# A change to a kernel

A Trainium2 kernel in raw Bass. Each change is traced through the code before it is run; then its result is given, and at the end why.

## The inputs

From the reference program:

~~~python
D_MODEL = 2048
BATCH = 1
SEQ = 512
DEPTH = 1
CHUNK = 64
WINDOW = 128
WIN_CHUNKS = WINDOW // CHUNK
HEAD_DIM = 64
ATTN_WIDTH = D_MODEL // 2
N_Q_HEADS = ATTN_WIDTH // HEAD_DIM
N_KV_HEADS = 2
Q_PER_KV = N_Q_HEADS // N_KV_HEADS
KV_WIDTH = N_KV_HEADS * HEAD_DIM
POOL_WIDTH = D_MODEL - ATTN_WIDTH
POOL_WINDOWS = (2, 4, 8, 16)
N_POOL_GROUPS = len(POOL_WINDOWS)
POOL_GROUP = POOL_WIDTH // N_POOL_GROUPS
MIX_WIDTH = ATTN_WIDTH + POOL_WIDTH
MIX_IN = ATTN_WIDTH + 2 * KV_WIDTH + POOL_WIDTH
N_MEM = 256
X_HEADS = 4
X_HEAD_DIM = 128
X_WIDTH = X_HEADS * X_HEAD_DIM
N_GROUPS = 4
EXPERTS_PER_GROUP = 8
N_EXPERTS = N_GROUPS * EXPERTS_PER_GROUP
TOP_K = 2
D_FF_EXPERT = D_MODEL // 4
MOE_BLOCK = 128
EPS = 1e-6
NEG_INF = -1e30
kernel_name = "hybrid_swa_pool_memxattn_hmoe"
_drawn_inputs = setup_inputs
def setup_inputs(seed: int = 0) -> dict:
    key = jax.random.key(seed)
    ks = jax.random.split(key, 25)
    f32 = jnp.float32
    nrm = lambda k, shape, scale: jax.random.normal(k, shape, f32) * scale
    gain = lambda k, shape: 1.0 + 0.02 * jax.random.normal(k, shape, f32)
    L = DEPTH
    return {
        "x": nrm(ks[0], (BATCH, SEQ, D_MODEL), 1.0),
        "mem": nrm(ks[1], (BATCH, N_MEM, D_MODEL), 1.0),
        "mix_norm_g": gain(ks[2], (L, D_MODEL)),
        "w_in": nrm(ks[3], (L, D_MODEL, MIX_IN), D_MODEL ** -0.5),
        "q_norm_g": gain(ks[4], (L, HEAD_DIM)),
        "k_norm_g": gain(ks[5], (L, HEAD_DIM)),
        "sink_logits": nrm(ks[6], (L, N_Q_HEADS), 0.5),
        "pool_w": nrm(ks[7], (L, N_POOL_GROUPS, POOL_GROUP, POOL_GROUP), POOL_GROUP ** -0.5),
        "pool_scale": gain(ks[8], (L, POOL_WIDTH)),
        "w_out": nrm(ks[9], (L, MIX_WIDTH, D_MODEL), MIX_WIDTH ** -0.5),
        "xattn_norm_g": gain(ks[10], (L, D_MODEL)),
        "mem_norm_g": gain(ks[11], (L, D_MODEL)),
        "xq_w": nrm(ks[12], (L, D_MODEL, X_WIDTH), D_MODEL ** -0.5),
        "xkv_w": nrm(ks[13], (L, D_MODEL, 2 * X_WIDTH), D_MODEL ** -0.5),
        "xq_norm_g": gain(ks[14], (L, X_HEAD_DIM)),
        "xk_norm_g": gain(ks[15], (L, X_HEAD_DIM)),
        "xo_w": nrm(ks[16], (L, X_WIDTH, D_MODEL), X_WIDTH ** -0.5),
        "ffn_norm_g": gain(ks[17], (L, D_MODEL)),
        "router_group_w": nrm(ks[18], (L, D_MODEL, N_GROUPS), D_MODEL ** -0.5),
        "router_group_b": nrm(ks[19], (L, N_GROUPS), 0.01),
        "router_expert_w": nrm(ks[20], (L, N_GROUPS, D_MODEL, EXPERTS_PER_GROUP), D_MODEL ** -0.5),
        "router_expert_b": nrm(ks[21], (L, N_GROUPS, EXPERTS_PER_GROUP), 0.01),
        "expert_w_gate": nrm(ks[22], (L, N_EXPERTS, D_MODEL, D_FF_EXPERT), D_MODEL ** -0.5),
        "expert_w_up": nrm(ks[23], (L, N_EXPERTS, D_MODEL, D_FF_EXPERT), D_MODEL ** -0.5),
        "expert_w_down": nrm(ks[24], (L, N_EXPERTS, D_FF_EXPERT, D_MODEL), D_FF_EXPERT ** -0.5),
    }
def setup_inputs(seed=0):
    import zlib
    import numpy as np
    out = dict(_drawn_inputs(seed))
    spreads = {}
    factors = {'mix_norm_g': 2.712,
     'q_norm_g': 6.319,
     'k_norm_g': 8.0,
     'sink_logits': 3.421,
     'xattn_norm_g': 8.0,
     'mem_norm_g': 5.878,
     'xq_norm_g': 5.533,
     'xk_norm_g': 8.0,
     'router_group_b': 32.384,
     'router_expert_b': 47.192,
     'ffn_norm_g': 8.0}
    for name, (base, spread) in spreads.items():
        noise = np.random.default_rng([zlib.crc32(name.encode()), seed]).standard_normal(out[name].shape)
        drawn = base * np.exp(spread * noise) if base else spread * noise
        out[name] = jnp.asarray(drawn.astype(out[name].dtype))
    for name, factor in factors.items():
        out[name] = (out[name] * factor).astype(out[name].dtype)
    return out
~~~

## The kernel

This version passes the check below. Parts that the changes do not touch are left out, as marked.

~~~python
from contextlib import ExitStack
import concourse.bass as bass
from concourse import mybir
P = 128
F32 = mybir.dt.float32
I32 = mybir.dt.int32
F32R = mybir.dt.float32r
ALU = mybir.AluOpType
ACT = mybir.ActivationFunctionType
AX = mybir.AxisListType.X
ds = bass.ds
D = 2048
S = 512
NT = S // P
KD = D // P
# ... lines 16 to 20 left out
NCT = 18
# ... lines 22 to 27 left out
NE = NG * EPG
FF = 512
KF = FF // P
EPS = 1e-6
NEG = -1e30
SLOTS = 64
MORE = -(-S // SLOTS) - 1
NOVER = 2 * ((2 * S // (SLOTS + 1) + 1) // 2)
NBLK = NE + NOVER
TCOL = NBLK + 2
ABSENT = 1024
ROUND = 1.5 * 2.0 ** 29
CHK = 2048
TURN_BANKS = (2, 3, 6, 7)
POOL_BANKS = (4, 6, 7)
SCORE_BANKS = (0, 2, 1, 3)
LAST_BANKS = (6, 2, 6, 2, 4, 6, 2, 4)
NSLOT = 12
# ... lines 46 to 56 stand in the diff
        def sem(name):
            return ctx.enter_context(nc.semaphore(name))
        with ExitStack() as shared:
            shared.enter_context(nc.sbuf_tensor("slots_0_1", [P, 2 * CHK], F32))
            in_hi = shared.enter_context(nc.sbuf_tensor("w_in_high", [P, 2, KD // 2, P], F32R))
            in_lo = shared.enter_context(nc.sbuf_tensor("w_in_low", [P, 2, KD // 2, P], F32R))
            att_lo = shared.enter_context(nc.sbuf_tensor("attention_low", [P, KD // 2, S], F32R))
            w_hi = shared.enter_context(nc.sbuf_tensor("weight_high", [P, 4, 2, 512], F32R))
            w_lo = shared.enter_context(nc.sbuf_tensor("weight_low", [P, 4, 2, 512], F32R))
            top = shared.enter_context(nc.sbuf_tensor("slots_10_11", [P, 2, CHK], F32R))
        with ExitStack() as shared:
            shared.enter_context(nc.sbuf_tensor("slots_0_to_3", [P, 4 * CHK], F32))
# ... lines 69 to 73 left out
        ring = sb("weight_ring", [P, NSLOT * CHK])
# ... lines 75 to 77 left out
        with nc.sbuf_tensor("mix_high", [P, KD, S], F32R) as mix_hi:
# ... lines 79 to 82 left out
        H = sb("transposed_acts", [P, KD, S])
        with ExitStack() as shared:
# ... lines 85 to 87 left out
            spread = shared.enter_context(nc.sbuf_tensor("spread", [P, S], F32R))
            shared.enter_context(nc.sbuf_tensor("ramp_of_tokens", [P, S], F32))
            last_spread = shared.enter_context(nc.sbuf_tensor("last_spread", [P, S], F32R))
        with nc.sbuf_tensor("pool_low", [P, KD // 2, S], F32R) as pool_lo:
            pass
        PB = sb("proj_buffer", [P, NCT * S])
# ... lines 94 to 123 left out
        def slot(s):
            return ring[:, s * CHK:(s + 1) * CHK]
        hs = PB[:, 0:2 * D].rearrange("p (b d) -> p b d", b=2)
        proj = PB[:, :].rearrange("p (c s) -> p c s", s=S)
        qx = PB[:, 4096:6144].rearrange("p (h s) -> p h s", s=S)
        SX = PB[:, 6144:8192].rearrange("p (b n) -> p b n", b=2)
        wr = PB[:, 8192:8192 + KD * NCOL].rearrange("p (k c) -> p k c", c=NCOL)
        tri = PB[:, 8768:8896]
        tokf = PB[:, 8960:8960 + TCOL]
        gate = PB[:, 9024:9024 + TCOL]
        meta = PB[0:1, 9088:9088 + NOVER + 1].bitcast(I32)
        first_row = PB[0:1, 8768:8768 + 2 * SLOTS].bitcast(I32)
        ids = PB[0:NBLK, 9112:9112 + SLOTS].bitcast(I32)
        tramp = PB[:, 6656:7168]
        L = vx[:, :, :].rearrange("p m n -> p (m n)")[:, 512:512 + NT * (NG + 1) * EPG].rearrange("p (t c) -> p t c", t=NT)
        LT = [vx[:, 1, 256 + j * P:256 + (j + 1) * P] for j in range(2)]
        guT = ps[:, 1, :].rearrange("p (f n) -> p f n", n=P)
        whole = PB[:, 4096:5120].rearrange("p (b n) -> p b n", b=2)
        unused = PB[:, 5120:7168]
        vB = PB[:, 4096:5120].rearrange("p (e t c) -> p e t c", e=2, t=NT)
# ... lines 144 to 149 stand in the diff
        gu = PB[:, 8192:8192 + FF]
        last_act_t = PB[:, 8704:8704 + KF * SLOTS]
        scr = ring[:, NA * CHK:NSLOT * CHK]
        memx = scr[:, 0:4096].rearrange("p (t d) -> p t d", t=2)
        memT = scr[:, 4096:8192].rearrange("p (k m) -> p k m", m=NM)
        mem_hi = pool_lo[:, :, :].rearrange("p k s -> p (k s)").rearrange("p (k m) -> p k m", m=NM)
        mem_lo = w_hi[:, :, :, :].rearrange("p r k n -> p (r k n)").rearrange("p (k m) -> p k m", m=NM)
        kv_hi = [att_lo[:, :, :].rearrange("p k s -> p (k s)")[:, j * CHK:(j + 1) * CHK].rearrange("p (k n) -> p k n", n=XW)
                 for j in range(2)]
        kv_lo = [v_.rearrange("p (k n) -> p k n", n=XW) for v_ in
                 (w_lo[:, :, :, :].rearrange("p r k n -> p (r k n)")[:, CHK:2 * CHK], top[:, 0, :], top[:, 1, :])]
# ... lines 161 to 174 left out
        a_raw = scr[:, 12288:16384].rearrange("p (k s) -> p k s", s=S)
        dist = PB[:, 5120:5120 + WIN]
        mask = PB[:, 5376:5376 + WIN]
        def quarter(n, first, last):
            return ring[:, (4 + 2 * n) * CHK + first:(4 + 2 * n) * CHK + last]
        xo_raw = [quarter(n, CUT * 512, (CUT + XH) * 512).rearrange("p (c n) -> p c n", n=512) for n in range(4)]
        qn = quarter(0, 3584, 4096).rearrange("p (h n) -> p h n", n=XD)
        PTX = [quarter(1, 3584, 4096), quarter(2, 3584, 4096)]
        junk = quarter(3, 3584, 4096)
        G_MIX, G_XAT, G_MEM, G_FFN = 0, KD, 2 * KD, 3 * KD
        G_POOL = 4 * KD
        G_Q, G_K, G_XQ, G_XK = (G_POOL + POOLT + j for j in range(4))
# ... lines 187 to 192 stand in the diff
        gain_in = sem("gain_in")
        small_in = sem("small_in")
        consts = sem("consts")
        eps_set = sem("eps_set")
# ... lines 197 to 205 left out
        h_turned = sem("h_turned")
# ... lines 207 to 298 left out
        ids_ready = sem("ids_ready")
        first_rows = [sem("first_block_rows"), sem("second_block_rows")]
        block_rows = sem("block_rows")
        ids_stored = sem("ids_stored")
        pair_ids_in = sem("pair_ids_in")
        gu_copied = sem("gu_copied")
        gu_turned = sem("gu_turned")
        sil_ready = sem("sil_ready")
        act_ready = sem("act_ready")
# ... lines 308 to 329 left out
        for half in range(2):
# ... lines 331 to 337 left out
        for n, ct in enumerate([8] + list(range(8)) + list(range(9, NCT))):
# ... lines 339 to 343 left out
        for n in range(4):
            for at, c in enumerate(OUT_ORDER):
                early.append(((at + 1) % 4, w_out_v[:, 4 * c:4 * c + 4, n * 512:(n + 1) * 512], 512))
# ... lines 347 to 349 left out
        SEQ_XO = len(early)
        UE = SEQ_XO - 1
        loads_before = []
        for n, (s, _, _) in enumerate(early):
            loads_before.append(sum(1 for m in range(n) if early[m][0] == s))
        before_xo = [sum(1 for e in early if e[0] == s) for s in range(NSLOT)]
        early_loads = [n + (s in (4, 6, 8, 10)) for s, n in enumerate(before_xo)]
        def wait_past(eng, semaphore, value):
            if not isinstance(value, int) or value > 0:
# ... lines 359 to 361 left out
        def chunk_landed(eng, n):
            eng.wait_ge(landed[early[n][0]], 16 * (loads_before[n] + 1))
        def xo_landed(eng, n):
            eng.wait_ge(landed[4 + 2 * n], 16 * early_loads[4 + 2 * n])
        rq = {}
        def carve(spec):
            at = 4096
            for name, shape in spec:
# ... lines 370 to 372 left out
                v = PB[:, at:at + n]
# ... lines 374 to 378 left out
                at += n
            assert at <= 8192, at
        carve([("m1", (NT, NG + 1)), ("m2", (NT, NG + 1)), ("cand", (NT * (NG + 1), EPG)), ("ti", (NT, NG + 1)),
# ... lines 382 to 385 left out
               ("inside", (NT, NE)), ("beyond", (NT, NE)), ("place", (NT, NE)), ("sel", (2, NT, NE)), ("at", (2, NT)),
# ... lines 387 to 395 left out
        def expert_unit(e, u):
            if u < 4:
                return (gate_v, up_v)[u % 2][ds(e, 1), :, u // 2, :].rearrange("e p m -> p (e m)")
            return down_v[ds(e, 1), :, u - 4, :].rearrange("e p m -> p (e m)")
        LAST_UNITS = [(e, u) for e in (NE - 2, NE - 1) for u in range(4)]
        LAST_UNITS += [(e, 4 + half) for half in range(2) for e in (NE - 2, NE - 1)]
        last_down_v = expert_w_down[0].rearrange("e (p f) n -> e p f n", f=KF)
        def part_of(i):
            return i % NT, i // NT
        def unit_slot(u):
            return (4, 0, 2, 6, 8, 10)[u]
        def unit(u):
            return ring[:, unit_slot(u) * CHK:(unit_slot(u) + 2) * CHK]
        grow = PB[0:NGR, 8192:8192 + P]
        @block.sync
        def _(sp):
            for t in range(2):
                sp.dma_start(memx[:, t, :], mem[0, t * P:(t + 1) * P, :]).then_inc(mem_in[t], 16)
            for r0, v in ((G_FFN, ffn_norm_g), (G_POOL, pool_scale)):
                sp.dma_start(grow[r0:r0 + v.shape[1] // P, :], v[0].rearrange("(k p) -> k p", p=P)).then_inc(gain_in, 16)
            for r0, v in ((G_Q, q_norm_g), (G_K, k_norm_g)):
                sp.dma_start(grow[r0:r0 + 1, 0:P].rearrange("a (c n) -> a c n", c=2),
                             v[0:1, :].unsqueeze(1).broadcast_to([1, 2, HD])).then_inc(gain_in, 16)
            sp.wait_ge(gain_in, 16 * 9)
            for n, (s, src, width) in enumerate(early):
                for t in {2: (0, 1), 3: (2,), 4: (3,)}.get(n, ()):
                    sp.dma_start(X[:, t, :], x[0, t * P:(t + 1) * P, :]).then_inc(x_in[t], 16)
                if n == SEQ_OUT + 1:
                    sp.wait_ge(halves_used, HALVES_IN)
                if n == SEQ_OUT + 3:
                    for t in range(NT):
                        sp.dma_start(X[:, t, :], x[0, t * P:(t + 1) * P, :]).then_inc(x_again, 16)
                last = [m for m in range(n) if early[m][0] == s]
                if last:
                    sp.wait_ge(used, last[-1] + 1)
                sp.dma_start(slot(s).rearrange("p (k n) -> p k n", n=width), src).then_inc(landed[s], 16)
            sp.wait_ge(halves_used, HALVES_IN + 32)
            for n in range(4):
                sp.dma_start(xo_raw[n], xo_v[:, :, n * 512:(n + 1) * 512]).then_inc(landed[4 + 2 * n], 16)
            for u in (1, 2, 0, 3, 4, 5):
                if u == 1:
                    sp.wait_ge(used, SEQ_XQ + 2)
                if u == 2:
                    sp.wait_ge(xq_done, NT)
                if u in (0, 3, 4, 5):
                    quarters_done = (0, 3, 4, 5).index(u) + 1
                    sp.wait_ge(o_done, 24 + quarters_done)
# ... lines 443 to 448 stand in the diff
                n = buf.shape[1]
                sp.dma_start(buf, expert_unit(0, 3)[:, at:at + n]).then_inc(first_up_in, 16)
                at += n
            def load_units(e, b, which):
                for u in which:
                    sp.wait_ge(used, b * 6 + (UE - 6 + u + 1))
# ... lines 455 to 471 stand in the diff
                    s = unit_slot(k % 6)
                    sp.wait_ge(used, (NE - 2) * 6 + (UE - 6 + k + 1))
                    if u >= 4:
                        rows = KF if k < 11 else 2
                        cols = unit(k % 6).rearrange("p (f n) -> p f n", n=1024)
                        of_half = slice((u - 4) * 1024, (u - 3) * 1024)
                        sp.dma_start(cols[:, 0:rows, :], last_down_v[e, :, 0:rows, of_half]).then_inc(landed[s], 16)
                        if k == 11:
                            sp.dma_start(cols[:, 2:KF, :], last_down_v[e, :, 2:KF, of_half]).then_inc(last_rows_in, 16)
                    elif k not in (6, 7):
                        sp.dma_start(unit(k % 6), expert_unit(e, u)).then_inc(landed[s], 16)
                    elif k == 7:
                        for piece in range(2):
                            for side in range(2):
                                part = slice(piece * CHK, (piece + 1) * CHK)
                                sp.dma_start(unit(side)[:, part], expert_unit(e, 2 + side)[:, part]
                                             ).then_inc(landed[unit_slot(side)] if piece == 0 else last_pieces_in[side], 16)
            with sp.If(more > 0):
                with sp.Fori(NE - 2, NE) as b:
                    load_expert(b, b)
                with sp.Fori(0, NOVER) as j:
                    e = sp.value_load(meta[0:1, ds(j, 1)], min_val=0, max_val=NE - 1)
                    load_expert(e, j + NE)
            for i in range(2 * NT):
                t, side = part_of(i)
                sp.wait_ge(sum_ready, i + 1)
                sp.dma_start(out[0, t * P:(t + 1) * P, side * 1024:(side + 1) * 1024],
                             X[:, t, side * 1024:(side + 1) * 1024]).then_inc(stored, 16)
            sp.wait_ge(stored, 16 * 2 * NT)
        @block.gpsimd
        def _(pool):
# ... lines 503 to 530 left out
            for i in range(6):
                part = (slice(4 * (i // 2) + 4, 4 * (i // 2) + 8), slice(i % 2 * P, (i % 2 + 1) * P))
# ... lines 533 to 542 left out
            pool.wait_ge(used, 8)
# ... lines 544 to 556 left out
            for h in range(NH):
                slope = 2.0 ** (-8.0 * (head_at(h) + 1) / NH)
                for at, n, col in WINDOW[h % 2]:
                    part = bias[:, h, at:at + n]
# ... lines 561 to 592 left out
            pool.wait_ge(used, SEQ_POOL + 1)
            link(g.memset(tri, 1.0))
            g.affine_select(out=tri, in_=tri, compare_op=ALU.is_gt, fill=0.0, base=0,
                            pattern=[[1, P]], channel_multiplier=-1).then_inc(tri_ready, 1)
            for grp in range(NG):
                pool.dma_start(wr[:, :, grp * EPG:(grp + 1) * EPG],
                               router_expert_w[0, grp].rearrange("(p k) e -> p k e", k=KD)).then_inc(router_in, 16)
# ... lines 600 to 633 stand in the diff
            with pool.If(more > 0):
                with pool.Fori(NE // 2, NBLK // 2) as it:
                    pair_columns(it)
        @block.scalar
        def _(act):
# ... lines 639 to 669 left out
            def memory_high(b, t):
                act.wait_ge(hT_ready, 4 * t + b + 1)
                part = (slice(4 * b, 4 * b + 4), slice(t * P, (t + 1) * P))
                a.activation(mem_hi[:, part[0], part[1]], memT[:, part[0], part[1]], ACT.Copy).then_inc(mem_hi_ready, 1)
            def kv_high(j):
                n = KV_CUT[j]
                chunk_landed(act, n)
                if j < 2:
                    act.wait_ge(h_turned, 8)
                else:
                    act.wait_ge(used, KV_CUT[j - 2] + 1)
# ... lines 681 to 692 left out
            def tile_high(v, half):
                s = v // 2 % 2
                if half == 0:
                    act.wait_ge(landed[s], 16 * (loads_before[SEQ_K + v // 2] + 1))
# ... lines 697 to 716 left out
            act.wait_ge(used, 4)
# ... lines 718 to 730 left out
            act.wait_ge(used, 4)
# ... lines 732 to 746 left out
            act.wait_ge(used, 8)
# ... lines 748 to 761 left out
            a.activation(vTp[:, CHUNK:CHUNK + S], ps[:, 5, :], ACT.Copy).then_inc(v_copied, 1)
# ... lines 763 to 794 left out
            def pool_high(m):
                if m < 7:
                    act.wait_ge(pool_done, m + 1)
                else:
                    act.wait_ge(used, SEQ_POOL + 1)
# ... lines 800 to 877 left out
            def scaled_rows(t):
                act.wait_ge(rstd_done, 10 + t + 1)
                if t < 2:
                    act.wait_ge(h_turned, 40)
                else:
                    act.wait_ge(h_turned, 4 * (t + 9))
# ... lines 884 to 928 left out
            def gate_act(b, units=4):
                act.wait_ge(used, b * 6 + (UE + units))
                a.activation(gu.rearrange("q (f p) -> q f p", p=P), ps[:, 0, :].rearrange("q (p f) -> q f p", f=KF),
# ... lines 932 to 936 left out
            def down_act(b, par, high=y_hi, units=6):
                act.wait_ge(used, b * 6 + (UE + units))
                for side in range(2):
                    rows = slice(side * SLOTS, (side + 1) * SLOTS)
                    a.activation(high[par * SLOTS:(par + 1) * SLOTS, 2 * side:2 * side + 2, :], ps[rows, 4:6, :], ACT.Copy,
                                 scale=gate[rows, ds(b, 1)]).then_inc(y_act, 1)
            def block_act(b, par):
                gate_act(b)
                down_act(b, par)
# ... lines 946 to 955 stand in the diff
            block_act(0, 0)
            block_act(1, 1)
            more = act.value_load(meta[0:1, NOVER:NOVER + 1], min_val=0, max_val=NOVER)
            with act.Fori(1, NE // 2 - 1) as it:
                b = it * 2
                block_act(b, 0)
                block_act(b + 1, 1)
            with act.If(more < 1):
                gate_act(NE - 2)
                gate_act(NE - 1, units=2)
                for d, (e, u) in enumerate(LAST_UNITS[8:]):
                    par, half = e - (NE - 2), u - 4
                    act.wait_ge(last_down, d + 1)
                    for side in range(2):
                        rows = slice(side * SLOTS, (side + 1) * SLOTS)
                        a.activation(last_hi[par * SLOTS:(par + 1) * SLOTS, 2 * half + side, :], ps[rows, 4 * (1 - par) + half, :],
                                     ACT.Copy, scale=gate[rows, e:e + 1]).then_inc(y_act, 1)
            with act.If(more > 0):
                with act.Fori(NE // 2 - 1, NBLK // 2) as it:
                    b = it * 2
# ... lines 976 to 978 left out
        def _(dve):
# ... lines 980 to 995 left out
            def turned(T, dstT, at, gcol):
                for b in range(4):
                    dve.wait_ge(h_turned, T * 4 + b + 1)
                    v.tensor_tensor(dstT[:, 4 * b:4 * b + 4, at:at + P],
# ... lines 1000 to 1006 left out
            for t in range(2):
                for b in range(4):
                    if t == 0 and b == 1:
                        scale_front(1, memx[:, 1, :])
                    dve.wait_ge(h_turned, t * 4 + b + 1)
# ... lines 1012 to 1015 left out
            def kv_low(j):
                n = KV_CUT[j]
                for half in range(2):
                    dve.wait_ge(kv_hi_ready, 2 * j + half + 1)
                    part = slice(2 * half, 2 * half + 2)
                    v.tensor_tensor(kv_lo[n % 3][:, part, :], chunk(n, XW)[:, part, :], kv_hi[j % 2][:, part, :].bitcast(F32),
                                    ALU.subtract).then_inc(kv_lo_ready, 1)
            def rows_turned(t, first=0, last=4):
                for b in range(first, last):
                    i = 4 * t + b
                    dve.wait_ge(h_turned, (t + 2) * 4 + b + 1)
# ... lines 1027 to 1074 left out
            def normed_keys():
# ... lines 1076 to 1087 left out
                for g in range(2):
                    v.tensor_copy(kdup[(1 - g) * HD:(2 - g) * HD, g, CHUNK:CHUNK + S],
                                  kdup[g * HD:(g + 1) * HD, g, CHUNK:CHUNK + S]).then_inc(k_ready, 1)
# ... lines 1091 to 1214 left out
            def scale_rows(t):
# ... lines 1216 to 1220 left out
                if t >= 2:
                    dve.wait_ge(h_turned, 4 * T - 4)
# ... lines 1223 to 1271 left out
            def router_turned(t, part):
                for m in part:
                    b = (m + 2) % 4
                    dve.wait_ge(h_turned, (10 + t) * 4 + m + 1)
# ... lines 1276 to 1391 left out
            v.tensor_scalar(first_row, ps[0:1, 4, 0:2 * SLOTS], float(ABSENT), float(S - 1), ALU.add, ALU.min).then_inc(first_ids, 1)
# ... lines 1393 to 1396 left out
            link(v.tensor_reduce(r["at"], r["sel"], AX, ALU.add))
            link(v.tensor_scalar(r["bkn"], r["at"], -(SLOTS / 2 - 0.5), ROUND, ALU.add, ALU.add))
            link(v.tensor_scalar(r["bk"], r["bkn"], -ROUND, None, ALU.add))
            link(v.tensor_tensor(r["row"], r["at"], r["bk"], ALU.subtract))
# ... lines 1401 to 1409 left out
            link(v.reciprocal(r["gg"], r["gsum"]))
            dve.wait_ge(texp_done, 1)
            link(v.tensor_scalar(r["w"][:, 1], r["et"], 1.0, None, ALU.add))
            dve.wait_ge(tokens_done, 1)
# ... lines 1414 to 1419 stand in the diff
            v.tensor_tensor(r["Bw"], r["one"], wide(r["w"].rearrange("p k t -> p (k t)").unsqueeze(2), P, 2 * NT, TCOL),
                            ALU.mult).then_inc(gates_onehot, 1)
            link(v.tensor_tensor(r["ec"], wide(r["upto"].unsqueeze(1), P, NOVER, NE),
                                 wide(io64[:, 0:NOVER].unsqueeze(2), P, NOVER, NE), ALU.is_le))
# ... lines 1424 to 1430 left out
            def add_part_of(i, bank, done, signal):
                t, side = part_of(i)
                dve.wait_ge(part_done, done)
# ... lines 1434 to 1443 left out
            def y_rest(b, par, side, high, low):
                rows = slice(side * SLOTS, (side + 1) * SLOTS)
                dve.wait_ge(y_act, b * 2 + (side + 1))
                v.scalar_tensor_tensor(out=low[par * SLOTS:(par + 1) * SLOTS, 2 * side:2 * side + 2, :], in0=ps[rows, 4:6, :],
                                       scalar=gate[rows, ds(b, 1)],
                                       in1=high[par * SLOTS:(par + 1) * SLOTS, 2 * side:2 * side + 2, :].bitcast(F32),
                                       op0=ALU.mult, op1=ALU.subtract).then_inc(y_dve, 1)
            def block_dve(b, par, pair):
                if par == 0 and pair is not None:
                    add_parts(pair * 8 - 8, 0)
                gated(b)
                if par == 0 and pair is not None:
                    add_parts(pair * 8 - 8, 1)
                if par == 1:
                    v.tensor_scalar(spread[:, :], tramp, tokf[:, ds(b - 1, 1)], None, ALU.is_equal).then_inc(spread_ready, 1)
                for side in range(2):
                    y_rest(b, par, side, y_hi, y_lo)
            def last_blocks():
# ... lines 1462 to 1470 left out
                gated(b + 1, last_act_t)
                part_before(7)
                def last_rest(d):
                    e, u = LAST_UNITS[8 + d]
                    par, half = e - (NE - 2), u - 4
                    mine = slice(par * SLOTS, (par + 1) * SLOTS)
                    for side in range(2):
                        rows = slice(side * SLOTS, (side + 1) * SLOTS)
                        dve.wait_ge(y_act, 2 * NE - 4 + 2 * d + side + 1)
                        v.scalar_tensor_tensor(out=last_lo[mine, 2 * half + side, :], in0=ps[rows, 4 * (1 - par) + half, :],
# ... lines 1481 to 1496 left out
            more = dve.value_load(meta[0:1, NOVER:NOVER + 1], min_val=0, max_val=NOVER)
            with dve.Fori(1, NE // 2 - 1) as it:
                b = it * 2
                block_dve(b, 0, it)
                block_dve(b + 1, 1, it)
            with dve.If(more < 1):
                last_blocks()
            with dve.If(more > 0):
                with dve.Fori(NE // 2 - 1, NBLK // 2) as it:
                    b = it * 2
                    block_dve(b, 0, it)
                    block_dve(b + 1, 1, it)
                for half in range(2):
                    add_parts(4 * NBLK - 8, half, last=True)
        @block.tensor
        def _(pe):
            mm, turn = nc.tensor.matmul, nc.tensor.transpose
            def keep_busy(n):
                for _ in range(n):
# ... lines 1516 to 1519 left out
            turn(ps[:, 7, 0:NGR], PB[0:NGR, 8192:8192 + P], ident[0:NGR, 0:NGR]).then_inc(gain_turned, 1)
            def turn_tile(T, rows, first):
                pe.wait_ge(front_scaled, T + 1)
                for b in range(4):
# ... lines 1524 to 1527 left out
                    ins.then_inc(h_turned, 1)
            def memory_keys(c):
# ... lines 1530 to 1549 left out
                ins.then_inc(used, 1)
            def memory_values(c):
# ... lines 1552 to 1566 left out
                ins.then_inc(used, 1)
# ... lines 1568 to 1590 left out
            def col_tile(n, bank, between=None, at=3):
                for half in range(2):
                    pe.wait_ge(w_hi_ready, n * 2 + (half + 1))
                    pe.wait_ge(w_lo_ready, n * 2 + (half + 1))
                    for kk in range(KD // 2):
                        k = half * (KD // 2) + kk
                        high_k = mix_hi[:, k, :].rearrange("p (t n) -> p t n", n=P)
                        for part, (w_, h_) in enumerate(((in_hi, high_k), (in_hi, h_lo[:, :, k, :]), (in_lo, high_k))):
                            ins = mm(ps[:, bank, :].rearrange("p (t n) -> p t n", n=P), w_[:, half, kk, :], h_, start=(k == 0 and part == 0),
                                     stop=(k == KD - 1 and part == 2))
                            if half == 1 and kk == 0 and part == 0:
                                ins.then_inc(used, 1)
# ... lines 1603 to 1685 left out
            for m in range(8):
# ... lines 1687 to 1694 left out
                ins.then_inc(pool_done if m < 7 else used, 1)
# ... lines 1696 to 1700 left out
            def out_products(n, t, u):
# ... lines 1702 to 1705 left out
                for kk in range(2):
# ... lines 1707 to 1710 left out
                    for part, (m_, w_) in enumerate(((high_k, w_hi), (high_k, w_lo), (low, w_hi))):
                        ins = mm(ps[:, 4 * (n % 2) + t, :], m_, w_[:, r, kk, :],
                                 start=(u % 8 == 0 and kk == 0 and part == 0), stop=(u % 8 == 7 and kk == 1 and part == 2))
                        if half == 1 and t == 0 and kk == 0 and part == 0:
                            ins.then_inc(used, 1)
                return ins
            def turn_scaled(t):
                T = 6 + t
                pe.wait_ge(rows_scaled, t + 1)
                for b in range(4):
# ... lines 1721 to 1723 left out
                    ins.then_inc(h_turned, 1)
# ... lines 1725 to 1747 left out
            def queries(t):
# ... lines 1749 to 1751 left out
                for c in range(4):
# ... lines 1753 to 1762 left out
                    if t == NT - 1 and c < 3:
                        ins.then_inc(used, 1)
# ... lines 1765 to 1805 left out
            def cross_out(t):
                pe.wait_ge(oT_ready, t + 1)
                for n in range(4):
# ... lines 1809 to 1818 left out
                    ins = mm(ps[:, n % 2, :], H[:, CUT, part], xo_raw[n][:, CUT, :], start=False, stop=True)
                    ins.then_inc(o_done, 1)
            def turn_router(t, summed, part):
                pe.wait_ge(qx_ready, XH)
                pe.wait_ge(oT_ready, min(summed + 1, NT))
                for m in part:
# ... lines 1825 to 1831 left out
                    ins.then_inc(h_turned, 1)
            def logits(t, part):
# ... lines 1834 to 1836 left out
                for m in part:
                    b = (m + 2) % 4
                    pe.wait_ge(hT_ready, (10 + t) * 4 + m + 1)
                    for j in range(4):
                        k, side = 4 * b + j, j % 2
                        ins = mm(ps[side * SLOTS:side * SLOTS + NCOL, 5, t * P:(t + 1) * P], wr[:, k, :], H[:, k, t * P:(t + 1) * P],
# ... lines 1843 to 1916 left out
            pe.wait_ge(gates_onehot, 1)
            for n in range(2 * NT):
                ins = mm(ps[0:SLOTS, 5, 0:TCOL], P_r[:, n, :].bitcast(F32), rq["Bw"][:, n, :], start=(n == 0),
                         stop=(n == 2 * NT - 1))
# ... lines 1921 to 1936 stand in the diff
                return unit(u).rearrange("p (k n) -> p k n", n=FF)[:, kk, :]
            def spread_matmuls(i, bank, onehot, high, low, start=True, stop=True):
                t, side = part_of(i)
                for y in (high, low):
                    for n in range(2):
                        ins = mm(ps[:, bank + n, :], onehot[:, t * P:(t + 1) * P], y[:, 2 * side + n, :],
                                 start=(start and y is high), stop=(stop and y is low))
# ... lines 1944 to 1952 left out
            def last_pair(blocks):
                pe.wait_ge(y_dve, 2 * blocks)
                pe.wait_ge(spread_ready, blocks // 2)
                for half in range(2):
# ... lines 1957 to 1963 stand in the diff
                for c in range(2):
                    if c == 1 and between is not None:
                        between()
                    for kk in range(8):
                        k = 8 * c + kk
                        for side in range(2):
                            e, u = b, 2 * c + side
                            if place is not None:
# ... lines 1972 to 1976 left out
                            ins = mm(ps[side * SLOTS:(side + 1) * SLOTS, 0, :], xsT[:, k, par * SLOTS:(par + 1) * SLOTS],
                                     gate_up_weights(e, u, kk), start=(k == 0), stop=(k == KD - 1), skip_group_check=True)
                            if isinstance(b, int) and b == 0 and c == 0 and kk == 3:
                                ins.then_inc(first_used, 1)
                            if kk == 7:
                                ins.then_inc(used, 1)
            def turn_gu(b):
                pe.wait_ge(gu_copied, b + 1)
                for f in range(KF):
                    ins = turn(guT[:, f, :], gu[:, f * P:(f + 1) * P], ident[:, :])
                ins.then_inc(gu_turned, 1)
            def down(b, place=None):
                pe.wait_ge(act_ready, b + 1)
                wait_past(pe, y_dve, b * 2)
                for f in range(KF):
                    e, u = b, 4 + f // 2
                    if place is not None:
# ... lines 1994 to 1996 left out
                    w = unit(u)[:, f % 2 * D:(f % 2 + 1) * D]
                    for n in (0, 2, 1, 3):
                        half = slice(n // 2 * SLOTS, (n // 2 + 1) * SLOTS)
                        ins = mm(ps[half, 4 + n % 2, :], act_t[:, f * SLOTS:(f + 1) * SLOTS],
                                 w[:, n * 512:(n + 1) * 512], start=(f == 0), stop=(f == KF - 1), skip_group_check=True)
                    if f % 2 == 1:
                        ins.then_inc(used, 1)
            def block_pe(b, par, pair):
                gate_up(b, par)
                if par == 1:
                    turn_gu(b)
                    if pair is not None:
                        pe.wait_ge(part_added, pair * 8)
                behind = par == 0 and pair is not None
# ... lines 2011 to 2014 left out
                if par == 0:
# ... lines 2016 to 2019 left out
            def last_blocks():
# ... lines 2021 to 2041 left out
                def last_down_of(d):
                    e, u = LAST_UNITS[8 + d]
                    par, half = e - (NE - 2), u - 4
                    at = (8 + d) % 6
                    x = (act_t, last_act_t)[par]
                    for f in range(KF):
                        if f == 0:
                            expert_landed(NE - 1, at)
                        if d == 3 and f == 2:
                            pe.wait_ge(last_rows_in, 16)
                        w = unit(at)[:, f * 1024:(f + 1) * 1024]
                        for side in range(2):
                            ins = mm(ps[side * SLOTS:(side + 1) * SLOTS, 4 * (1 - par) + half, :], x[:, f * SLOTS:(f + 1) * SLOTS],
                                     w[:, side * 512:(side + 1) * 512], start=(f == 0), stop=(f == KF - 1),
                                     skip_group_check=True)
                    ins.then_inc(last_down, 1)
                def last_part(i):
                    freed = {2: 1, 3: 2, 5: 3, 6: 4, 7: 5}.get(i)
                    if freed is not None:
# ... lines 2061 to 2120 left out
~~~

## The check

Each version is built for the chip and then run in the instruction-level simulator with its race detector on. The run must end, and the outputs must be finite and agree with the reference within bounds. A version can fail by a data race, a semaphore race, a deadlock, NaN or inf, wrong values, a read of memory that it has not written, or a refusal by the build. The simulator fills memory that was never written with NaN and refuses most reads of bytes that still belong to an earlier tile.

## Change 1, to the kernel above

~~~diff
--- before.py
+++ after.py
@@ -46,11 +46,12 @@
 NA = 4
 NCOL = NG + NE
 CUT = 3
+BY_ACT, BY_DVE = 24, 14
 def hybrid_block(nc, x, mem, mix_norm_g, w_in, q_norm_g, k_norm_g, sink_logits, pool_w, pool_scale,
                  w_out, xattn_norm_g, mem_norm_g, xq_w, xkv_w, xq_norm_g, xk_norm_g, xo_w, ffn_norm_g,
                  router_group_w, router_group_b, router_expert_w, router_expert_b,
                  expert_w_gate, expert_w_up, expert_w_down, out):
-    ids_dram = nc.dram_tensor("block_ids", (NBLK // 2, 2 * SLOTS), I32, kind="Internal").ap()
+    ids_dram = nc.dram_tensor("block_ids", (NBLK // 2 + 1, 2 * SLOTS), I32, kind="Internal").ap()
     with ExitStack() as ctx:
         def sb(name, shape, dt=F32):
             return ctx.enter_context(nc.sbuf_tensor(name, shape, dt))
@@ -144,6 +145,7 @@
         spare = PB[:, 4096:6144].rearrange("p (t n) -> p t n", n=512)
         Hf = H[:, :, :].rearrange("p k s -> p (k s)")
         xsT = PB[:, 0:KD * P].rearrange("p (k n) -> p k n", n=P)
+        second_gate = PB[:, 2048:4096]
         first_up = [PB[:, 4096:6144], kx[:, :, :].rearrange("p h n -> p (h n)"), vx[:, :, :].rearrange("p m n -> p (m n)")]
         act_t = PB[:, 7680:7680 + KF * SLOTS]
         sil = PB[:, 7936:7936 + KF * SLOTS]
@@ -187,6 +189,7 @@
         landed = [sem(f"landed{s}") for s in range(NSLOT)]
         used = sem("chunks_used")
         first_up_in = sem("first_up_in")
+        half_gate_in = [sem("second_gate_half_in"), sem("third_gate_half_in")]
         first_used = sem("first_halves_used")
         mem_in = [sem("mem_in0"), sem("mem_in1")]
         x_in = [sem(f"x_in{t}") for t in range(NT)]
@@ -443,6 +446,8 @@
                 if u == 5:
                     sp.wait_ge(parts_done, 32)
                 sp.dma_start(unit(u), expert_unit(1 if u == 3 else 0, u)).then_inc(landed[unit_slot(u)], 16)
+            sp.wait_ge(h_turned, 56)
+            sp.dma_start(second_gate, expert_unit(1, 0)[:, 0:CHK]).then_inc(half_gate_in[0], 16)
             sp.wait_ge(table_ready, 1)
             at = 0
             for buf in first_up:
@@ -455,17 +460,21 @@
                     sp.dma_start(unit(u), expert_unit(e, u)).then_inc(landed[unit_slot(u)], 16)
             def load_expert(e, b):
                 load_units(e, b, range(6))
-            for half in range(2):
-                for u in range(2):
-                    if half == 0:
-                        sp.wait_ge(first_used, u + 1)
-                    else:
-                        sp.wait_ge(used, UE + u + 1)
-                    sp.dma_start(unit(u)[:, half * CHK:(half + 1) * CHK], expert_unit(1, u)[:, half * CHK:(half + 1) * CHK]
-                                 ).then_inc(landed[unit_slot(u)], 16)
+            def load_half(e, u, half):
+                part = slice(half * CHK, (half + 1) * CHK)
+                sp.dma_start(unit(u)[:, part], expert_unit(e, u)[:, part]).then_inc(landed[unit_slot(u)], 16)
+            sp.wait_ge(first_used, 2)
+            load_half(1, 1, 0)
+            for u in range(2):
+                sp.wait_ge(used, UE + u + 1)
+                load_half(1, u, 1)
             load_units(1, 1, (2, 4, 5))
+            sp.dma_start(unit(0)[:, 0:CHK], expert_unit(2, 0)[:, 0:CHK]).then_inc(half_gate_in[1], 16)
+            sp.wait_ge(used, 2 * 6 + (UE - 6 + 1))
+            load_half(2, 0, 1)
+            load_units(2, 2, range(1, 6))
             more = sp.value_load(meta[0:1, NOVER:NOVER + 1], min_val=0, max_val=NOVER)
-            with sp.Fori(2, NE - 2) as b:
+            with sp.Fori(3, NE - 2) as b:
                 load_expert(b, b)
             with sp.If(more < 1):
                 for k, (e, u) in enumerate(LAST_UNITS):
@@ -600,34 +609,38 @@
             pool.dma_start(wr[:, :, NE:NCOL], router_group_w[0].rearrange("(p k) e -> p k e", k=KD)).then_inc(router_in, 16)
             pool.wait_ge(xo_part, NT)
             g.memset(L[:, :, :], NEG).then_inc(logits_padded, 1)
-            def copy_columns(tokens, par, first, done, free=None):
+            def copy_columns(tokens, par, first, done, free=None, loaded=None):
                 for at in range(first, SLOTS, 32):
+                    n = min(32, SLOTS - at)
                     _, where = nc.values_load_multi_w_load_instructions(
-                        tokens[:, at:at + 32], engines=(mybir.EngineType.Pool,), min_val=0, max_val=S - 1)
-                    if at == 0:
+                        tokens[:, at:at + n], engines=(mybir.EngineType.Pool,), min_val=0, max_val=S - 1)
+                    if at == 0 and free is not None:
                         pool.wait_ge(gu_copied, free)
-                    for j in range(32):
+                    if at + n == SLOTS and loaded is not None:
+                        loaded()
+                    for j in range(n):
                         ins = g.tensor_copy(xsT[:, :, par * SLOTS + at + j], H[:, :, ds(where[j], 1)].rearrange("p k n -> p (k n)"))
                 ins.then_inc(done, 1)
             pool.wait_ge(first_ids, 1)
             pool.wait_ge(h_turned, 56)
-            for par in range(2):
-                copy_columns(first_row[0:1, par * SLOTS:(par + 1) * SLOTS], par, 32, first_rows[par])
+            copy_columns(first_row[0:1, 0:SLOTS], 0, BY_ACT + BY_DVE, first_rows[0])
+            pool.wait_ge(ids_ready, 1)
+            pool.dma_start(ids_dram[0:NBLK // 2, :].rearrange("j (e s) -> (j e) s", e=2), ids[:, :]).then_inc(ids_stored, 16)
+            copy_columns(first_row[0:1, SLOTS:2 * SLOTS], 1, 28, first_rows[1])
             pool.wait_ge(table_ready, 1)
             g.iota(tramp, pattern=[[1, S]], base=0, channel_multiplier=0,
                    allow_small_or_imprecise_dtypes=True).then_inc(tramp_ready, 1)
-            pool.wait_ge(ids_ready, 1)
-            pool.dma_start(ids_dram.rearrange("j (e s) -> (j e) s", e=2), ids[:, :]).then_inc(ids_stored, 16)
             pool.wait_ge(first_rows[1], 2)
             pool.wait_ge(ids_stored, 16)
-            def block_columns(b, par):
-                copy_columns(first_row[0:1, par * SLOTS:(par + 1) * SLOTS], par, 0, block_rows, free=pool.to_reg(b - 1))
+            def load_ids(it):
+                pool.dma_start(first_row[0:1, :], ids_dram[ds(it, 1), :]).then_inc(pair_ids_in, 16)
             def pair_columns(it):
-                pool.dma_start(first_row[0:1, :], ids_dram[ds(it, 1), :]).then_inc(pair_ids_in, 16)
                 landed_ids = pool.to_reg(it * 16)
                 pool.wait_ge(pair_ids_in, landed_ids)
-                block_columns(it * 2, 0)
-                block_columns(it * 2 + 1, 1)
+                for par in range(2):
+                    copy_columns(first_row[0:1, par * SLOTS:(par + 1) * SLOTS], par, 0, block_rows,
+                                 free=pool.to_reg(it * 2 + par - 1), loaded=(lambda: load_ids(it + 1)) if par else None)
+            load_ids(1)
             with pool.Fori(1, NE // 2) as it:
                 pair_columns(it)
             more = pool.value_load(meta[0:1, NOVER:NOVER + 1], min_val=0, max_val=NOVER)
@@ -946,10 +959,10 @@
             act.wait_ge(first_ids, 1)
             act.wait_ge(h_turned, 56)
             act.wait_ge(hT_ready, 56)
-            for par in range(2):
+            for par, n in enumerate((BY_ACT, 28)):
                 _, where = nc.values_load_multi_w_load_instructions(
-                    first_row[0:1, par * SLOTS:par * SLOTS + 32], engines=(mybir.EngineType.Activation,), min_val=0, max_val=S - 1)
-                for j in range(32):
+                    first_row[0:1, par * SLOTS:par * SLOTS + n], engines=(mybir.EngineType.Activation,), min_val=0, max_val=S - 1)
+                for j in range(n):
                     ins = a.activation(xsT[:, :, par * SLOTS + j], H[:, :, ds(where[j], 1)].rearrange("p k n -> p (k n)"), ACT.Copy)
                 ins.then_inc(first_rows[par], 1)
             act.wait_ge(table_ready, 1)
@@ -1414,6 +1427,12 @@
             link(v.tensor_scalar(tokf[0:SLOTS, :], ps[0:SLOTS, 4, 0:TCOL], float(ABSENT), None, ALU.add))
             link(v.tensor_scalar(tokf[SLOTS:P, 0:TCOL - 1], ps[0:SLOTS, 4, 1:TCOL], float(ABSENT), None, ALU.add))
             v.tensor_scalar(ids[:, :], ps[0:NBLK, 6, 0:SLOTS], float(ABSENT), float(S - 1), ALU.add, ALU.min).then_inc(ids_ready, 1)
+            dve.wait_ge(h_turned, 56)
+            _, where = nc.values_load_multi_w_load_instructions(
+                first_row[0:1, BY_ACT:BY_ACT + BY_DVE], engines=(mybir.EngineType.DVE,), min_val=0, max_val=S - 1)
+            for j in range(BY_DVE):
+                ins = v.tensor_copy(xsT[:, :, BY_ACT + j], H[:, :, ds(where[j], 1)].rearrange("p k n -> p (k n)"))
+            ins.then_inc(first_rows[0], 1)
             link(v.reciprocal(r["w"][:, 1], r["w"][:, 1]))
             link(v.tensor_tensor(r["w"][:, 0], r["gg"], r["w"][:, 1], ALU.mult))
             link(v.tensor_tensor(r["w"][:, 1], r["w"][:, 0], r["et"], ALU.mult))
@@ -1921,16 +1940,20 @@
             ins.then_inc(gates_done, 1)
             def expert_landed(b, u):
                 s = unit_slot(u)
+                if isinstance(b, int) and b in (1, 2) and u == 0:
+                    pe.wait_ge(half_gate_in[b - 1], 16)
                 if isinstance(b, int) and b == 0 and u == 3:
                     pe.wait_ge(first_up_in, 16 * 3)
                 else:
                     loads = 1
                     if u == 3:
                         loads -= 1
-                    if u < 2 and not (isinstance(b, int) and b < 1):
+                    if u == 1 and not (isinstance(b, int) and b < 1):
                         loads += 1
                     pe.wait_ge(landed[s], b * 16 + 16 * (early_loads[s] + loads))
             def gate_up_weights(b, u, kk):
+                if isinstance(b, int) and b == 1 and u == 0 and kk < 4:
+                    return second_gate.rearrange("p (k n) -> p k n", n=FF)[:, kk, :]
                 if isinstance(b, int) and b == 0 and u == 3:
                     part = first_up[0 if kk < 4 else kk // 2 - 1].rearrange("p (k n) -> p k n", n=FF)
                     return part[:, kk if kk < 4 else kk % 2, :]
@@ -1957,7 +1980,7 @@
                     spread_parts(0, half, last=True)
             def gate_up(b, par, place=None, between=None):
                 if isinstance(b, int) and b < 2:
-                    pe.wait_ge(first_rows[b], 2)
+                    pe.wait_ge(first_rows[b], 3 - b)
                 else:
                     pe.wait_ge(block_rows, b - 1)
                 wait_past(pe, gu_copied, b)
~~~

### Trace

1. Hunks in order.
 - Adds `BY_ACT, BY_DVE = 24, 14`, and gives `ids_dram` `NBLK // 2 + 1` rows.
 - Adds `second_gate = PB[:, 2048:4096]`.
 - Adds the two semaphores `half_gate_in`.
 - SP loads half of expert 1's unit 0 into `second_gate` after `h_turned` 56.
 - SP reorders the loads of experts 1 and 2; its loop starts at 3.
 - Pool: `copy_columns` takes odd sizes and a `loaded` callback, the ids store moves up, and `load_ids` runs one pair ahead into `first_row`.
 - Act copies 24 and 28 columns.
 - DVE copies 14 columns and increments `first_rows[0]`.
 - PE: new waits in `expert_landed`, a new weight source, and `3 - b` on `first_rows`.

2. Constants. NE = 32. 1024 // 65 = 15, so NOVER = 16, NBLK = 48 and NBLK // 2 = 24. `ids_dram` has rows 0..24. The store fills `ids_dram[0:NBLK // 2, :]`, rows 0..23, and row 24 is never written.

3. Do the columns of blocks 0 and 1 tile 0..63? Block 0: Act 0..23, DVE 24..37, Pool from 38 with n = min(32, 26) = 26, so 38..63. Block 1: Act 0..27, Pool 28..59 then 60..63. Increments on `first_rows[0]` are 3 and on `first_rows[1]` 2; the PE waits `3 - b` give 3 and 2. Closed.

4. DVE's copies: `first_row` was written by DVE itself with `first_ids`, and several `link(...)` operations on DVE and the write of `ids` come between. The Trainium skill's VectorE page warns that adjacent same-engine read-after-write is not safe. Here the read is far behind, with the waits of those `link(...)` operations likely between. What `link` waits on is left out. The H columns are finished by `router_turned` on this same engine. No fault is shown.

5. Could `load_ids(1)` overwrite `first_row` while DVE still loads 24..37 from it? Pool waits `table_ready` and `first_rows[1]` 2, not `first_rows[0]`. The increment of `table_ready` is in omitted lines; SP uses it as the release of DVE's scratch at 4096, which fits an increment after these copies. Left open, not counted.

6. `second_gate` holds 2048 columns, four kk rows of 512. xsT is `PB[:, 0:KD * P]`, columns 0..2047, so they are disjoint. `hs` covers 0..4095; its last readers are the turns, and T = 10..13 ends at h_turned 56, which SP waits for. `gate_up_weights` uses it for b == 1, u == 0, kk < 4, behind `half_gate_in[0]` 16. Closed, given block 1 is built with the integer 1 as on Act.

7. Counts on `landed[4]` (unit 0). Expert 0: 1 load. Expert 1: `load_half(1, 0, 1)`, second. Expert 2: `load_half(2, 0, 1)`, third. PE waits b*16 + 16*(early + 1): for b = 1 two, for b = 2 three. On `landed[0]` (unit 1): expert 1 brings two halves, so b = 1 needs three and the formula gives 1 + 2 = 3. Unit 3: loads = 0, expert 1's early load is number 1. Counts agree.

8. Reuse of unit 0. `first_used` 2 comes from kk == 3 of u = 1, after which `load_half(1, 1, 0)` overwrites rows already used. The second halves wait UE + 1 and UE + 2, right. Expert 2's first half is loaded after `load_units(1, 1, (2, 4, 5))`, whose last wait is UE + 6, so expert 0 is finished with it. The second half waits 12 + UE - 5 = UE + 7, expert 1's u = 0. These write-after-read orders close.

9. Does PE wait for expert 2's first half? It lands on `half_gate_in[1]`, awaited only under `isinstance(b, int) and b in (1, 2)`. Act and DVE run blocks 2 and up as `Fori(1, NE // 2 - 1)` with `b = it * 2`, a runtime value. If PE's loop, which stands in omitted and unchanged lines, has that form, b is no int at block 2. PE would then wait only for `landed[4]`, which counts the other half. The DMA page says that DMAs through one queue are not ordered in completion. That would be an unordered DMA write against a PE read of `unit(0)[:, 0:CHK]`, unless the full count of the other half, issued later on the same SP queue, covers it. Likely, but the loop header is not printed.

10. Pool's prefetch, first trip: `load_ids(1)` gives 16; at it = 1 Pool waits 16, copies par 0, and in par 1 at = 32 the ids are read to registers before `loaded()` issues `load_ids(2)`. All 128 ids have been read to registers by then, at most 32 at a time, so the overwrite is behind its reads. Middle, it = 8: wait 128, issue row 9. Last, it = 15: wait 240, issue `load_ids(16)`, completing at 256.

11. Who waits for 256? Of the `wait_ge` calls, only the one in `pair_columns(16)` inside `pool.If(more > 0)`. With `more < 1` no `wait_ge` does: before the change `pair_ids_in` reached only 240 on that path, so no unchanged `wait_ge` can ask for 256, and the diff adds none outside `pair_columns`.

12. What does that DMA hit? `first_row` is `PB[0:1, 8768:8896]`. `last_act_t = PB[:, 8704:8704 + KF * SLOTS]` is PB[:, 8704:8960], which contains 8768..8895 on partition 0. On the `more < 1` path DVE runs `gated(b + 1, last_act_t)`, and PE reads it as `x = (act_t, last_act_t)[par]` in `last_down_of`.

13. Is there an indirect order? Pool's `block_rows` increment follows its tensor copies; it says nothing of the DMA issued before them. PE's block 31 starts from `block_rows`, then DVE writes `last_act_t`. So the path covers the DMA's issue, not its completion; the DMA page says only the full completion semaphore shows that data landed. DMA write against DVE write and PE read: unordered. In the old code each ids DMA was awaited before its columns were copied, so the overlap was harmless; the prefetch removes that.

14. With `more > 0` the last trip, it = 23, issues `load_ids(24)`, reading the row that step 2 found unwritten. On that path the fault of step 12 is absent, since `last_blocks` is not run. About 32 tokens per expert on average against 64 slots makes `more < 1` the likelier path.

15. Ranking. Step 9's race, if PE's loop matches the other engines' and the other half's count does not cover it, is met first, at block 2. Step 13's race follows from printed lines on the likely path, whatever the timing. The unwritten row needs the other path. The forecast is a data race.

Verdict before the run: it fails with a data race (chance of passing: 6 in 100).

### Result

The version failed with a data race.

~~~text
RaceCondition: Single-core race (core 0)
WRITE(proj_buffer) without proper synchronization with prior op WRITE(proj_buffer) that updates pair_ids_in to 256, but this WRITE only waited on pair_ids_in >= 240. The prior op is SDMA packets on SWDGE queue 0 (qPoolDynamic) engines 0,1,2,3,4,5,6,7,8,9,10,11,12,13,14,15 (#25 on engine 0).
Prior Instruction I-3300 :  PL DMACopy out=[dt.int32@proj_buffer_set+8768:[[9216, 1], [8, 16], [1, 8]], R64[Pool_bcreg0_lo:Pool_bcreg0_hi]] in=[dt.int32@block_ids_set:R[Pool_tmp_3298][[8, 16], [1, 1], [1, 8]], R64[Pool_bcreg0_lo:Pool_bcreg0_hi]] queue=qPoolDynamic mode=Copy oob_is_err=True cce_op=AluOpType.bypass single_packet=False ant_dge_precooked=False  update:S[pair_ids_in]+=16
Current Instruction I-8301 : DVE TensorTensor wait:S[sil_ready]>=32 out=[dt.float32@proj_buffer_set+8704:[[9216, 128], [1, 256]]] in=[dt.float32@proj_buffer_set+7936:[[9216, 128], [1, 256]], dt.float32@ps_set+576:[[4096, 128], [128, 4], [1, 64]]] op=AluOpType.mult  update:S[act_ready]++1
~~~

## Trying a fix

Steps 11 to 13 found it: row 16's DMA (`pair_ids_in` 256) is unordered with DVE's `TensorTensor` into `last_act_t` at 8704; only 240 was awaited. Pool must await each prefetch before `block_rows` increments; waiting after the loop is too late. Step 14's row 24 also needs filling.

~~~diff
--- before.py
+++ after.py
@@ -610,5 +610,5 @@
             pool.wait_ge(xo_part, NT)
             g.memset(L[:, :, :], NEG).then_inc(logits_padded, 1)
-            def copy_columns(tokens, par, first, done, free=None, loaded=None):
+            def copy_columns(tokens, par, first, done, free=None, loaded=None, arrived=None):
                 for at in range(first, SLOTS, 32):
                     n = min(32, SLOTS - at)
@@ -620,4 +620,6 @@
                         loaded()
                     for j in range(n):
+                        if at + j == SLOTS - 1 and arrived is not None:
+                            pool.wait_ge(pair_ids_in, arrived)
                         ins = g.tensor_copy(xsT[:, :, par * SLOTS + at + j], H[:, :, ds(where[j], 1)].rearrange("p k n -> p (k n)"))
                 ins.then_inc(done, 1)
@@ -633,13 +635,16 @@
             pool.wait_ge(first_rows[1], 2)
             pool.wait_ge(ids_stored, 16)
+            pool.dma_start(ids_dram[NBLK // 2:NBLK // 2 + 1, :], first_row[0:1, :]).then_inc(ids_stored, 16)
+            pool.wait_ge(ids_stored, 32)
             def load_ids(it):
                 pool.dma_start(first_row[0:1, :], ids_dram[ds(it, 1), :]).then_inc(pair_ids_in, 16)
             def pair_columns(it):
-                landed_ids = pool.to_reg(it * 16)
-                pool.wait_ge(pair_ids_in, landed_ids)
+                landed_ids = pool.to_reg(it * 16 + 16)
                 for par in range(2):
                     copy_columns(first_row[0:1, par * SLOTS:(par + 1) * SLOTS], par, 0, block_rows,
-                                 free=pool.to_reg(it * 2 + par - 1), loaded=(lambda: load_ids(it + 1)) if par else None)
+                                 free=pool.to_reg(it * 2 + par - 1), loaded=(lambda: load_ids(it + 1)) if par else None,
+                                 arrived=landed_ids if par else None)
             load_ids(1)
+            pool.wait_ge(pair_ids_in, 16)
             with pool.Fori(1, NE // 2) as it:
                 pair_columns(it)
~~~

The wait for 256 now precedes the copy that increments `block_rows` for block 31, so the DMA is ordered before PE's block and DVE's write. Row 24 is filled from `first_row` before the first prefetch. New risks are an unseen use of `ids_stored`, the longer life of the `landed_ids` register, and a second fault in the tail. Block 2 was already passed, so success is likely. Chance of passing: 86 in 100.

The patched version passed the check.

The run confirms that the reported race is gone; the patched version was not run on a chip. The patch cures the fault and keeps the prefetch, giving up its overlap with the last column copy of each trip. "Pool must await each prefetch before `block_rows` increments" is too strong: in the failing version each earlier prefetch was already awaited at the head of the next trip, and only the last one met `last_act_t`. Moving that buffer, or issuing the prefetch of row 16 only on the `more > 0` path, where `pair_columns(16)` needs it, should also remove this race. The row 24 store was not tested alone.

## Why change 1 failed

The DMA page of the Trainium skill gives the rule: only the full completion increment shows that data has landed. Before the change, `pair_columns` waited for its own ids DMA ahead of its copies, so `block_rows` carried that completion onward. A chip has no order for the unawaited DMA either, so late ids could overwrite activations on partition 0 before the PE reads them. That harm is not run.

The trace in hindsight. The forecast was right. Steps 10 to 13 decided it.

Step 9 rested on PE's left-out loop header, and its "Likely" is not borne out. The message names another pair, and the patched version keeps those waits and passes, so that doubt is settled for the check. Step 15's "is met first, at block 2" was conditional on it and falls with it. Step 5's doubt about `table_ready` also rested on left-out lines; the patched version keeps that release and passes.

Step 14's row 24 is filled in the patched version. Its read belongs to the `more > 0` path, which no printed result shows being run.

To carry over. When a DMA load is moved one loop trip ahead, find who waits for the load issued by the last trip on every path, and compare its target columns with each alias of that buffer used after the loop.
